# A change to a kernel

A Trainium2 kernel in Tile. Each change is traced through the code before it is run; then its result is given, and at the end why.

## The inputs

From the reference program:

~~~python
D_MODEL = 1024
BATCH = 1
SEQ = 512
DEPTH = 2
CTX_LEN = 256
GRID_W = 64
N_MIXERS = 2
EXPAND = 2
D_INNER = EXPAND * D_MODEL
HG_DK = 128
HG_HEADS = D_INNER // HG_DK
HG_DV = D_INNER // HG_HEADS
HG_CHUNK = 32
HG_IN_COLS = 5 * D_INNER
DA_HEADS = 16
DA_DQK = 64
DA_DV = 2 * DA_DQK
DA_IN_COLS = 4 * D_INNER
Q_BLOCK = 128
ROPE_THETA = 10000.0
EPS = 1e-6
N_HGRN_LAYERS = (DEPTH + N_MIXERS - 1) // N_MIXERS
N_DIFF_LAYERS = DEPTH // N_MIXERS
kernel_name = "hybrid_hgrn2_diffattn_dit_block"
F32 = jnp.float32
_drawn_inputs = setup_inputs
def setup_inputs(seed: int = 0) -> dict:
    key = jax.random.key(seed)
    ks = jax.random.split(key, 20)
    def nrm(k, shape, s):
        return jax.random.normal(k, shape, F32) * s
    return {
        "x": nrm(ks[0], (BATCH, SEQ, D_MODEL), 1.0),
        "c": nrm(ks[1], (BATCH, D_MODEL), 1.0),
        "ctx": nrm(ks[2], (BATCH, CTX_LEN, D_MODEL), 1.0),
        "c_ctx": nrm(ks[3], (D_MODEL,), 1.0),
        "w_ada": nrm(ks[4], (DEPTH, D_MODEL, 3 * D_MODEL), 0.5 * D_MODEL ** -0.5),
        "b_ada": nrm(ks[5], (DEPTH, 3 * D_MODEL), 0.01),
        "norm_g": 1.0 + nrm(ks[6], (DEPTH, D_MODEL), 0.02),
        "hg_w_in": nrm(ks[7], (N_HGRN_LAYERS, D_MODEL, HG_IN_COLS), D_MODEL ** -0.5),
        "hg_lb_logits": nrm(ks[8], (N_HGRN_LAYERS + 1, 2, D_INNER), 0.5),
        "hg_norm_g": 1.0 + nrm(ks[9], (N_HGRN_LAYERS, D_INNER), 0.02),
        "hg_w_out": nrm(ks[10], (N_HGRN_LAYERS, D_INNER, D_MODEL), D_INNER ** -0.5),
        "da_w_in": nrm(ks[11], (N_DIFF_LAYERS, D_MODEL, DA_IN_COLS), D_MODEL ** -0.5),
        "da_lam_q1": nrm(ks[12], (N_DIFF_LAYERS, DA_DQK), 0.1),
        "da_lam_k1": nrm(ks[13], (N_DIFF_LAYERS, DA_DQK), 0.1),
        "da_lam_q2": nrm(ks[14], (N_DIFF_LAYERS, DA_DQK), 0.1),
        "da_lam_k2": nrm(ks[15], (N_DIFF_LAYERS, DA_DQK), 0.1),
        "da_subln_g": 1.0 + nrm(ks[16], (N_DIFF_LAYERS, DA_DV), 0.02),
        "da_w_out": nrm(ks[17], (N_DIFF_LAYERS, D_INNER, D_MODEL), D_INNER ** -0.5),
        "final_g": 1.0 + nrm(ks[18], (D_MODEL,), 0.02),
    }
def setup_inputs(seed=0):
    import zlib
    import numpy as np
    out = dict(_drawn_inputs(seed))
    spreads = {}
    factors = {'b_ada': 5.284,
     'norm_g': 8.0,
     'hg_lb_logits': 7.32,
     'hg_norm_g': 8.0,
     'da_lam_q1': 7.422,
     'da_lam_k1': 2.989,
     'da_lam_q2': 64.0,
     'da_lam_k2': 6.757,
     'da_subln_g': 39.297,
     'final_g': 8.403}
    for name, (base, spread) in spreads.items():
        noise = np.random.default_rng([zlib.crc32(name.encode()), seed]).standard_normal(out[name].shape)
        drawn = base * np.exp(spread * noise) if base else spread * noise
        out[name] = __import__('jax').numpy.asarray(drawn.astype(out[name].dtype))
    for name, factor in factors.items():
        out[name] = (out[name] * factor).astype(out[name].dtype)
    return out
~~~

## The kernel

This version passes the check below. Parts that the changes do not touch are left out, as marked.

~~~python
import math
from collections import defaultdict
from contextlib import ExitStack
import numpy as np
import concourse.bacc as _bacc
import concourse.bass as bass
import concourse.tile as tile
from concourse import mybir
from concourse._compat import with_exitstack
from concourse.bass_utils import run_bass_kernel_spmd
from concourse.masks import make_identity
F32 = mybir.dt.float32
# ... lines 13 to 16 left out
AX = mybir.AxisListType
PSUM = bass.MemoryType.PSUM
DRAM = bass.MemoryType.DRAM
P = 128
D = 1024
KT = D // P
# ... lines 23 to 25 left out
LAT = 512
TOK = CTX + LAT
# ... lines 28 to 30 left out
LAMBDA_INIT = 0.8 - 0.6 * math.exp(-0.3)
RSQRT_SEED = 0x5F3759DF
SLOTS = {"bg": 2, "ps": 3, "pt": 1, "raw": 4, "raw0": 12, "w": 4, "y": 2, "q": 2, "FK": 2, "Q": 2, "t3": 3, "AD": 2,
         "A": 1, "S": 1, "KT": 2, "v": 2, "gate": 1, "hf": 2, "xgc": 2, "xnc": 2, "resc": 1, "jkc": 1, "hfc": 2,
# ... lines 35 to 37 left out
class Order:
# ... lines 39 to 45 left out
    def spawn(self, gen, prio, t=0.0):
        self.seq += 1
        pr = {"gen": gen, "prio": prio, "t": t, "seq": self.seq, "op": None, "eng": None}
        self.procs.append(pr)
        self.advance(pr)
    def advance(self, pr):
        while True:
# ... lines 53 to 58 left out
            kind = pr["op"][0]
            if kind == "op":
                return
            if kind == "wait":
# ... lines 63 to 65 left out
            elif kind == "acquire":
# ... lines 67 to 72 left out
            elif kind == "release":
                self.free[pr["op"][1]].append(pr["t"])
                self.dirty = True
            elif kind == "set":
                self.events[pr["op"][1]] = pr["t"] + pr["op"][2]
                self.dirty = True
            elif kind == "spawn":
                op = pr["op"]
                pr["op"] = None
                self.spawn(op[1], op[2], pr["t"])
# ... lines 83 to 118 left out
def dve(n, fn, ops=1, fast=False):
    return ("op", "DVE", n / (1920.0 if fast else 960.0) + 0.07 * ops, fn, True)
def act(n, fn, ops=1, extra=0.0):
    return ("op", "ACT", n / 1200.0 + 0.11 * ops + extra, fn, True)
def dma(nbytes, fn):
    return ("op", "DMA", nbytes / 360e3, fn, False)
def wait(ev):
    return ("wait", ev)
# ... lines 127 to 132 left out
def spawn(gen, prio):
    return ("spawn", gen, prio)
PR_EVAC, PR_SPLIT, PR_CHAIN, PR_FILL, PR_LOAD = 0, 1, 2, 3, 4
RAW = ("raw", "raw0")
class Unit:
    count = 0
    def __init__(self, src, shape, kind, after=None):
        self.src, self.shape, self.kind, self.after = src, shape, kind, after
        self.slots = [kind]
        self.raw = self.H = self.L = None
        Unit.count += 1
        self.id = Unit.count
    def ready(self):
        return ("ld" if self.kind in RAW else "W", self.id)
@with_exitstack
def tile_kernel(ctx: ExitStack, tc: tile.TileContext, a: dict, out: bass.AP):
    nc = tc.nc
    order = Order()
    const = ctx.enter_context(tc.tile_pool(name="const", bufs=1))
    hpool = ctx.enter_context(tc.tile_pool(name="h", bufs=1))
    wpool = ctx.enter_context(tc.tile_pool(name="w", bufs=2))
    tiny = ctx.enter_context(tc.tile_pool(name="tiny", bufs=4))
# ... lines 155 to 157 left out
    yT1_d = dram.tile([DI, LAT], F32, name="yT1_d")
    x1_d = dram.tile([LAT, D], F32, name="x1_d")
    ident = const.tile([P, P], F32, name="ident")
    make_identity(nc, ident)
    hH = [hpool.tile([P, KT, n], F32R, name=f"hH{i}") for i, n in enumerate((LAT, CTX))]
    hL = [hpool.tile([P, KT, n], F32R, name=f"hL{i}") for i, n in enumerate((LAT, CTX))]
# ... lines 164 to 169 left out
    def rsqrt(ss, n, inv):
        def t(nm, dt=F32):
            return tiny.tile([P, n], dt, name="rs_" + nm, tag=f"rs_{nm}{n}", bufs=2)
        v, sd, h, u, r = t("v"), t("s", I32), t("h"), t("u"), t("r")
        nc.vector.tensor_scalar(v, ss, inv, EPS, op0=ALU.mult, op1=ALU.add)
        nc.vector.tensor_scalar(sd, v.bitcast(I32), 1, None, op0=ALU.logical_shift_right)
        nc.vector.tensor_scalar(sd, sd, -1, RSQRT_SEED, op0=ALU.mult, op1=ALU.add)
        nc.vector.tensor_scalar(h, v, -0.5, None, op0=ALU.mult)
        cur = sd.bitcast(F32)
        for _ in range(3):
            nc.vector.tensor_tensor(u, cur, cur, op=ALU.mult)
            nc.vector.tensor_tensor(u, u, h, op=ALU.mult)
            nc.vector.scalar_tensor_tensor(r, u, 1.5, cur, op0=ALU.add, op1=ALU.mult)
# ... lines 183 to 185 left out
    units = []
    ypool = {}
    def unit_load(u):
        tag = "raw0" if u.kind == "raw0" else "raw"
        pool = spool if u.kind == "raw0" else wpool
        u.raw = pool.tile([P] + u.shape, F32, name="raw", tag=tag, bufs=SLOTS[tag])
        nc.sync.dma_start(out=u.raw, in_=u.src())
    def unit_h(u):
        if u.kind == "w":
# ... lines 195 to 203 left out
    def loader():
        for u in units:
            if u.after is not None:
                yield wait(u.after)
            yield acquire("raw0" if u.kind == "raw0" else "raw")
            yield dma(size(u) * 4 * P, lambda u=u: unit_load(u))
            yield setev(("ld", u.id), size(u) * 4 * P / 360e3 + 2.0)
    def split_h():
        for u in units:
            if u.kind in RAW:
                continue
            yield wait(("ld", u.id))
            if u.kind == "y":
# ... lines 217 to 221 left out
    def split_l():
        for u in units:
            if u.kind in RAW:
# ... lines 225 to 232 left out
    def piece(us, body):
        pieces.append((us, body))
        if us[0].kind in RAW:
            held.append([LATE, us])
            return
        units.extend(us)
        for h in held:
            h[0] -= len(us)
        while held and held[0][0] <= 0:
            units.extend(held.pop(0)[1])
    def use(us, body):
        for u in us:
            if u.kind not in RAW:
                yield wait(u.ready())
        yield from body()
        for u in us:
            if u.kind not in RAW:
                yield release(u.kind)
    def fill():
        for us, body in pieces:
            yield from use(us, body)
# ... lines 254 to 258 left out
    def proj_T(unit, parts, layer):
        n = KT * 3
        def step(kt):
            for k, (W, hh) in enumerate(((unit.H, hH), (unit.H, hL), (unit.L, hH))):
# ... lines 263 to 265 left out
        cost = sum(3 * (0.002 + (LAT if r == 0 else CTX) / 2400.0) for _, r in parts)
# ... lines 267 to 271 left out
    def proj_N(acc, us, t, layer):
# ... lines 273 to 276 left out
        def step(kts):
            for kt in kts:
                un, k = us[kt // 4], kt % 4
                for j, (hh, W) in enumerate(((hH, un.H), (hH, un.L), (hL, un.H))):
# ... lines 281 to 297 left out
    lvl_mask = const.tile([P, 5, 32], I32, name="lvl_mask")
    nc.gpsimd.dma_start(out=lvl_mask, in_=a["lvl_mask"])
    vT = const.tile([P, P], F32, name="vT")
    vT2 = const.tile([P, 40], F32, name="vT2")
    sil = const.tile([P, KT, 32], F32, name="sil")
    lb = const.tile([P, 2, NH], F32, name="lb")
    omlb = const.tile([P, 2, NH], F32, name="omlb")
    AB = const.tile([P, 2, 2, KT], F32, name="AB")
    gRow = const.tile([P, 512], F32, name="gRow")
    gate = const.tile([P, 2, D], F32, name="gate")
    def setup_params():
# ... lines 309 to 311 left out
        nc.vector.tensor_copy(out=vT2[:, 0:33], in_=tp[:, P:P + 33])
        nc.vector.memset(sil, 0.0)
        sgm = tiny.tile([P, 16], F32, name="sgm")
        nc.scalar.activation(out=sgm, in_=vT2[:, 0:16], func=AF.Sigmoid)
        nc.vector.tensor_tensor(out=sil[:, :, 0:2], in0=vT2[:, 0:16].rearrange("p (r k) -> p k r", r=2),
                                in1=sgm.rearrange("p (r k) -> p k r", r=2), op=ALU.mult)
        nc.vector.tensor_copy(out=vT, in_=tp[:, 0:P])
        m = tiny.tile([P, 32], F32, name="lbm")
        e = tiny.tile([P, 2, 32], F32, name="lbe")
# ... lines 321 to 324 left out
        nc.vector.tensor_tensor(out=m, in0=e[:, 0], in1=e[:, 1], op=ALU.add)
        nc.vector.reciprocal(out=m, in_=m)
        lbf = lb.rearrange("p d h -> p (d h)")
        nc.vector.tensor_tensor(out=lbf, in0=e[:, 0], in1=m, op=ALU.mult)
        nc.vector.tensor_scalar(omlb.rearrange("p d h -> p (d h)"), lbf, -1.0, 1.0, op0=ALU.mult, op1=ALU.add)
    def ada_block(layer, b):
        w = a["w_ada"][layer]
        kind = "raw" if layer else "raw0"
        us = [Unit(lambda c=c, h=h: w[512 * h:512 * h + 512, c * D + 256 * b:c * D + 256 * b + 256]
                   .rearrange("(k p) c -> p k c", p=P), [4, 256], kind) for h in range(2) for c in range(2)]
        st = {}
        def mm(kts):
            for kt in kts:
                for c in range(2):
                    for j in range(2):
                        g = 64 * c + 32 * j
                        nc.tensor.matmul(st["acc"][g:g + 32, 0:P], sil[:, kt, :],
                                         us[2 * (kt // 4) + c].raw[:, kt % 4, j * P:j * P + P],
                                         start=(kt == 0), stop=(kt == KT - 1), skip_group_check=True,
                                         tile_position=(0, g))
        def evac():
            st["row"] = tiny.tile([P, P], F32, name="ada_row", tag="ada_row", bufs=1)
            nc.scalar.copy(out=st["row"], in_=st["acc"][:, 0:P])
        def finish():
# ... lines 349 to 351 left out
            for r in range(2):
                for c in range(2):
                    nc.vector.tensor_tensor(out=AB[:, r, 1 - c, ks], in0=tpv[:, c, :, r], in1=bT[:, c, ks], op=ALU.add)
                nc.vector.scalar_tensor_tensor(out=AB[:, r, 0, ks], in0=AB[:, r, 0, ks], scalar=1.0,
                                               in1=vT[:, 48 + 8 * layer + 2 * b:50 + 8 * layer + 2 * b],
                                               op0=ALU.add, op1=ALU.mult)
        def tail():
            yield act(P, evac)
            yield pe(0.107, lambda: nc.tensor.transpose(st["acc"][:, P:2 * P], st["row"], ident))
            yield dve(0, finish, ops=12)
            yield release("ps")
            yield setev(("AB", layer, b))
        def body():
            yield acquire("ps")
            st["acc"] = ps()
            for h in range(2):
                for u in us[2 * h:2 * h + 2]:
# ... lines 369 to 371 left out
                yield release(kind)
                yield release(kind)
            yield spawn(tail(), PR_EVAC)
        return us, body
    def ada_gate(layer, j, rows):
        us = [Unit(lambda k2=k2: a["w_ada"][layer, 256 * k2:256 * k2 + 256, 2 * D + 512 * j:2 * D + 512 * j + 512]
                   .rearrange("(k p) c -> p k c", p=P), [2, 512], "raw") for k2 in range(4)]
        st = {}
        def mm(m):
            for g in range(4):
                kt = 4 * m + g
                nc.tensor.matmul(st["acc"][32 * g:32 * g + 32], sil[:, kt, :], us[kt // 2].raw[:, kt % 2, :],
# ... lines 384 to 387 left out
        def bcast(i, r):
            sel = tiny.tile([P, 1], F32, name="sel", tag="sel")
            nc.vector.tensor_tensor(out=sel, in0=ident[:, r:r + 1], in1=ident[:, 2:3], op=ALU.add)
            for g in range(1, 4):
                nc.vector.tensor_tensor(out=sel, in0=sel, in1=ident[:, 32 * g + r:32 * g + r + 1], op=ALU.add)
            gp = ps()
            nc.tensor.matmul(gp, sel.broadcast_to([P, P]), gRow, start=True, stop=True)
            nc.scalar.copy(out=gate[:, i, 512 * j:512 * j + 512], in_=gp)
        def tail():
# ... lines 397 to 400 left out
            for i, r in enumerate(rows):
                yield acquire("ps")
                yield dve(0, lambda: None, ops=1)
# ... lines 404 to 406 left out
            yield setev(("gate", layer, j))
        def body():
            yield acquire("ps")
            st["acc"] = ps()
            for m in range(2):
                for u in us[2 * m:2 * m + 2]:
# ... lines 413 to 416 left out
            yield spawn(tail(), PR_EVAC)
        return us, body
# ... lines 419 to 422 left out
    def h_tile(xn, t0, r, kt, tmp, tag, layer):
# ... lines 424 to 427 left out
        def tr():
            st["tp"] = {"bg": bg, "pt": pt, "ps": ps}[bank]()
            for t, x in enumerate(xn):
                nc.tensor.transpose(st["tp"][:, t * P:(t + 1) * P], x[:, kt * P:(kt + 1) * P], ident)
        def modulate():
            st["hf"] = tmp.tile([P, w], F32, name="hf", tag=tag, bufs=SLOTS[tag])
            nc.vector.tensor_scalar(st["hf"], st["tp"][:, 0:w], AB[:, r, 0, kt:kt + 1], AB[:, r, 1, kt:kt + 1],
                                    op0=ALU.mult, op1=ALU.add)
# ... lines 436 to 448 left out
        else:
            yield acquire(tag)
            yield dve(w, modulate, ops=2)
# ... lines 452 to 458 left out
    xin = spool.tile([P, NT, D], F32, name="xin")
# ... lines 460 to 463 left out
    junk = spool.tile([P, D], F32, name="junk")
    setup_params()
    for h in range(3):
        for t in (2 * h, 2 * h + 1):
            norm_stats(xin[:, t], ss0[:, t:t + 1], junk, pin=True)
        r0 = rsqrt(ss0[:, 2 * h:2 * h + 2], 2, 1.0 / D)
        for i in range(2):
            t = 2 * h + i
            nc.vector.tensor_scalar(xin[:, t], xin[:, t], r0[:, i:i + 1], None, op0=ALU.mult)
    for e, t in (("DMA", 13.0), ("ACT", 17.5), ("DVE", 21.5), ("PE", 9.0)):
        order.clock[e] = t
    def h_start():
        for kt in range(KT):
            yield wait(("AB", 0, kt // 2))
            for r, ts in ((1, range(2)), (0, range(2, NT))):
                yield spawn(h_tile([xin[:, t] for t in ts], 0, r, kt, spool, "hf", 0), PR_EVAC)
# ... lines 480 to 488 left out
    def tok0(p, name, base):
        us = units_N(w0, base + p * 256)
        def evac(acc, ts):
# ... lines 492 to 496 left out
            else:
                yield act(n * 256, lambda: nc.scalar.activation(out=dv, in_=pv, func=AF.Sigmoid))
                yield dve(n * 256, lambda: nc.vector.tensor_tensor(out=dv, in0=pv, in1=dv, op=ALU.mult))
# ... lines 500 to 502 left out
        def body():
# ... lines 504 to 506 left out
            for ts in ((0, 1, 2, 3), (4, 5)):
                yield acquire("bg")
                acc = bg()
                for i, t in enumerate(ts):
                    yield from proj_N(acc[:, i * 256:i * 256 + 256], us, t, 0)
                yield spawn(evac(acc, ts), PR_EVAC)
        piece(us, body)
    def feat0(n, unit, name, split=False):
        st = heads[n]
        def q_evac(acc):
# ... lines 517 to 520 left out
            yield dve(TOK, lambda: nc.vector.tensor_tensor(out=q, in0=acc, in1=q, op=ALU.mult))
            yield release("bg")
            yield setev(("q", n))
        def z_evac(acc, d, banks):
# ... lines 525 to 539 left out
            yield dve(TOK, lambda: nc.vector.tensor_scalar(f, f, om, lb[:, d, n:n + 1], op0=ALU.mult, op1=ALU.add),
                      ops=2, fast=True)
            yield dve(TOK, lambda: nc.vector.tensor_scalar(k, k, om, None, op0=ALU.mult), ops=2, fast=True)
            yield setev(("z", n, d))
        def body_split():
# ... lines 545 to 551 left out
            yield spawn(z_evac([(c, slice(0, CTX)), (l, slice(CTX, TOK))], 1, ["ps", "ps"]), PR_EVAC)
        def body():
            yield acquire("bg")
            acc = bg()
            yield from proj_T(unit, [(acc[:, CTX:LAT], 1), (acc[:, LAT:2 * LAT], 0)], 0)
            run = acc[:, CTX:2 * LAT]
            evac = q_evac(run) if name == "q" else z_evac([(run, slice(0, TOK))], 0 if name == "zf" else 1, ["bg"])
            yield spawn(evac, PR_EVAC)
        return [unit], body_split if split else body
    FEATS = (("q", 0), ("zf", DI), ("zb", 2 * DI))
    def scan(n):
# ... lines 563 to 571 left out
        def init_q():
            s["Q"] = sc.tile([P, 2, TOK], F32, name="Q", tag="Q", bufs=SLOTS["Q"])
            nc.vector.tensor_tensor(out=s["Q"], in0=st["q"][:, None, :].broadcast_to([P, 2, TOK]), in1=st["F"],
                                    op=ALU.mult)
        def init_ks():
            s["ks"] = sc.tile([P, TOK], F32, name="ks", tag="t3", bufs=SLOTS["t3"])
            nc.vector.tensor_tensor(out=s["ks"], in0=st["K"][:, 0], in1=st["K"][:, 1], op=ALU.add)
# ... lines 579 to 606 left out
        def grow_q(li):
            z, nb = 1 << li, TOK >> li
            nc.vector.tensor_tensor(out=blocks(s["Q"], li), in0=blocks(s["Q"], li),
                                    in1=view(s["T", li], 1, [[nb - 1, 2], [2, nb // 2], [0, z]]), op=ALU.mult)
        def grow_k(li):
            z, nb = 1 << li, TOK >> li
            nc.vector.tensor_tensor(out=blocks(st["K"], li), in0=blocks(st["K"], li),
                                    in1=view(s["T", li], nb + 1, [[-(nb + 1), 2], [2, nb // 2], [0, z]]), op=ALU.mult)
        def grow_t(li):
# ... lines 616 to 620 left out
            nc.vector.tensor_tensor(out=T2, in0=view(T, 0, [[nb, 2], [2, nb // 2]]),
                                    in1=view(T, 1, [[nb, 2], [2, nb // 2]]), op=ALU.mult)
        def keys():
            s["T", 0] = st["F"]
            for li in range(7):
# ... lines 626 to 629 left out
                else:
                    yield wait(ev("lv", li))
# ... lines 632 to 667 left out
        def fine():
# ... lines 669 to 671 left out
            yield act(4 * 192, expand, ops=4)
            yield release("AD")
            yield setev(ev("A", 0))
        def coarse(k, fn, n, ops):
            yield wait(ev("A", 0))
            yield act(n, fn, ops=ops)
# ... lines 678 to 681 left out
        def key_tr(g):
            s["pt"] = pt((2, 2, P))
            for i, k in enumerate(groups[g]):
# ... lines 685 to 698 left out
        def state_mm(g):
            v = pair["v"][:, :, cols]
            s["sp"] = ps((2, 2, P))
            for i, k in enumerate(groups[g]):
# ... lines 703 to 705 left out
        def state_up(g, acc):
# ... lines 707 to 709 left out
            for i, k in enumerate(groups[g]):
                for d in range(2):
# ... lines 712 to 714 left out
                    else:
                        nc.vector.scalar_tensor_tensor(out=S[:, d, k], in0=S[:, d, k - 1],
                                                       scalar=s["T", 7][:, 1 - d, c:c + 1], in1=acc[:, i, d],
                                                       op0=ALU.mult, op1=ALU.add)
        before = ({1: 0, 2: 1, 3: 2, 4: 3, 5: 4}, {0: 0, 5: 1, 4: 2, 3: 3, 2: 4})
        def outputs(grp, first):
            v = pair["v"][:, :, cols]
            po = ps((3, P))
            for i, c in enumerate(grp):
# ... lines 724 to 727 left out
                for k, (l, r) in enumerate(terms):
# ... lines 729 to 731 left out
        def squares(grp):
            if "ss" not in s:
                s["ss"] = tiny.tile([P, NT], F32, name="ss", tag="ss6")
# ... lines 735 to 739 left out
        def gated():
            sg = pair["gate"][:, :, cols]
            s["y"] = sc.tile([P, NT, P], F32, name="y", tag="t3", bufs=SLOTS["t3"])
            for c in range(NT):
                nc.vector.scalar_tensor_tensor(out=s["y"][:, c], in0=s["o", c], scalar=s["r"][:, c:c + 1],
                                               in1=sg[:, c], op0=ALU.mult, op1=ALU.mult)
# ... lines 746 to 749 left out
        def y_copy(lo, hi):
            if lo == 0:
                s["yT"] = sc.tile([P, TOK], F32, name="yT", tag="t3", bufs=SLOTS["t3"])
            nc.scalar.activation(out=s["yT"][:, lo * P:hi * P], in_=s["pt"][:, 0:(hi - lo) * P], func=AF.Copy,
                                 scale=vT2[:, 16 + n:17 + n])
        def kept(t, k):
            return t[1][:, 3 * k:3 * k + 3].rearrange("p a b -> p (a b)")
        def y_high(lo, hi):
            nc.scalar.activation(out=kept(hH, n - KEEP)[:, lo * P:hi * P], in_=s["pt"][:, 0:(hi - lo) * P],
                                 func=AF.Copy, scale=vT2[:, 16 + n:17 + n])
        def y_low(lo, hi):
            sl = slice(lo * P, hi * P)
            nc.vector.scalar_tensor_tensor(out=kept(hL, n - KEEP)[:, sl], in0=s["pt"][:, 0:(hi - lo) * P],
                                           scalar=vT2[:, 16 + n:17 + n], in1=kept(hH, n - KEEP)[:, sl].bitcast(F32),
                                           op0=ALU.mult, op1=ALU.subtract)
        def readout():
            yield act(768, lambda: squares(s["grp"][1]), ops=3, extra=0.3)
            yield dve(RSQRT, norm)
            yield wait(("gate", n // 2))
            yield acquire("t3")
            yield dve(TOK, gated, ops=6)
            yield release("ps")
            yield release("ps")
            if n % 2:
                yield release("gate")
# ... lines 775 to 792 left out
        def main():
# ... lines 794 to 797 left out
            yield spawn(keys(), PR_CHAIN)
# ... lines 799 to 820 left out
            yield spawn(fine(), PR_CHAIN)
# ... lines 822 to 825 left out
            yield setev(ev("lv", 5))
            yield spawn(coarse(1, out32, 768, 4), PR_CHAIN)
# ... lines 828 to 833 left out
            yield setev(ev("lv", 6))
            yield spawn(coarse(2, out64, 768, 2), PR_CHAIN)
# ... lines 836 to 840 left out
            yield spawn(key_tokens(), PR_CHAIN)
            yield wait(ev("T", 7))
            yield acquire("S")
            for g in range(3):
# ... lines 845 to 849 left out
                yield dve(256 * len(groups[g]), lambda: state_up(g, acc), ops=2 * len(groups[g]))
# ... lines 851 to 854 left out
            s["grp"] = ((2, 1, 0), (5, 4, 3))
            yield acquire("ps")
            yield pe(7 * 0.218, lambda: outputs(s["grp"][0], 1))
            yield acquire("ps")
            yield spawn(sq0(), PR_CHAIN)
            yield pe(9 * 0.218, lambda: outputs(s["grp"][1], 0))
            yield release("Q")
            yield release("A")
            yield release("S")
            if n % 2:
                yield release("v")
            yield wait(ev("sq0"))
            yield from readout()
            yield setev(("scanned", n))
        def sq0():
            yield act(384, lambda: squares(s["grp"][0]), ops=3, extra=0.3)
            yield setev(ev("sq0"))
        return main()
    def out_proj(layer, yT_d, w_out, tiles, acc_fn, res, finish, phase):
        st = {}
        w = len(tiles) * P
        def kept(t, kt):
            if layer:
                return t[0][:, kt - KEEP]
            return t[1][:, 3 * (kt - KEEP):3 * (kt - KEEP) + 3].rearrange("p a b -> p (a b)")
        def mm(kt, yu, wu, i, js=(0, 1)):
            if yu is None:
                tl = slice((tiles[0] + i) * P, (tiles[0] + i + 1) * P)
                yH, yL = kept(hH, kt)[:, tl], kept(hL, kt)[:, tl]
            else:
                tl = slice(i * P, (i + 1) * P)
                yH, yL = yu.H[:, kt % 4, tl], yu.L[:, kt % 4, tl]
            for k, (yy, W) in enumerate(((yH, wu.H), (yH, wu.L), (yL, wu.H))):
                for j in js:
                    nc.tensor.matmul(st["acc"][i][j], yy, W[:, 512 * j:512 * j + 512],
                                     start=(kt == 0 and k == 0), stop=(kt == NH - 1 and k == 2))
        def alloc(i):
            st.setdefault("acc", {})[i] = acc_fn[i]()
        yu, rest = None, []
        for kt in range(NH):
            us = []
            if kt >= KEEP:
                yu = None
            elif kt % 4 == 0:
                k2 = min(kt + 4, KEEP)
                yu = Unit(lambda kt=kt, k2=k2: yT_d[kt * P:k2 * P, tiles[0] * P:tiles[0] * P + w]
                          .rearrange("(k p) t -> p k t", p=P), [k2 - kt, w], "y", after=(f"y{layer}", k2 - 1))
                yu.phase, yu.slots = phase, {"scan": ["FK"], "att": ["Ks", "S1"]}.get(phase, ["y"])
                us.append(yu)
            wu = Unit(lambda kt=kt: w_out[kt * P:(kt + 1) * P, :], [D], "w")
            us.append(wu)
            def body(kt=kt, yu=yu, wu=wu):
                if yu is None:
                    yield wait((f"y{layer}", kt))
                else:
                    yield wait(yu.ready())
                for i in range(len(tiles)):
                    if kt == 0:
                        for r in res[i]:
                            yield acquire(r)
# ... lines 915 to 920 stand in the diff
            else:
                pieces.append(([wu], body))
        def done(kt, yu):
            if yu and kt in (3, 7, 11, KEEP - 1):
                for q in yu.slots:
                    yield release(q)
        def last():
            for i in range(len(tiles)):
                final = i == len(tiles) - 1
                for js in ((0,), (1,)) if final and layer and tiles[-1] == 3 else ((0, 1),):
                    for kt, yu, wu in rest:
                        if i == 0:
                            yield wait((f"y{layer}", kt) if yu is None else yu.ready())
                            yield wait(wu.ready())
                        yield pe(3 * len(js) * 0.216, lambda: mm(kt, yu, wu, i, js))
                        if final and js[-1] == 1:
                            yield release("w")
                            yield from done(kt, yu)
                    for j in js:
                        yield setev(("acc", layer, tiles[i], j))
                    if i == 0:
                        yield spawn(finish(tiles, st["acc"], res), PR_EVAC)
        pieces.append(([], last))
    def big_acc():
        t = bg()
        return [t[:, 0:512], t[:, 512:1024]]
    def small_acc():
        return [ps(), ps()]
    def finish0(tiles, acc, res):
        r = 1 if tiles[0] == 0 else 0
        row = (tiles[0] - 2 + 2 * r) * P
        src = a["ctx"] if r else a["x"]
        if r:
            yield wait("octx")
            pool, tags = env["octx"], {k: k + "c" for k in ("xg", "xn", "res", "jk", "hf")}
        else:
            pool, tags = env["sc"], {"xg": "v", "xn": "Q", "res": "S", "jk": "gate", "hf": "KT"}
        def buf(k):
            return pool.tile([P, D], F32, name=k, tag=tags[k], bufs=SLOTS[tags[k]])
        for j in range(2):
            yield wait(("gate", 0, j))
        ss = tiny.tile([P, 2], F32, name="ss2", tag="ss2")
        xs, xn, st = [], [], {}
        for i in range(2):
            yield acquire(tags["xg"])
            xs.append(buf("xg"))
            nc.gpsimd.dma_start(out=xs[i], in_=src[0, row + i * P:row + i * P + P])
        yield setev(("xg", tiles[0]), 3.5)
        yield wait(("xg", tiles[0]))
        def gated(i):
            t = st["t"] = buf("res")
            for j in range(2):
                sl = slice(512 * j, 512 * j + 512)
                nc.vector.tensor_tensor(out=t[:, sl], in0=acc[i][j], in1=gate[:, r, sl], op=ALU.mult)
        def stats(i):
            norm_stats(xs[i], ss[:, i:i + 1], buf("jk"))
            if not r:
                nc.gpsimd.dma_start(out=x1_d[row + i * P:row + i * P + P], in_=xs[i])
        for i in range(2):
            yield wait(("acc", 0, tiles[i], 1))
            yield acquire(tags["res"])
            yield dve(1024, lambda: gated(i), ops=2)
            for q in res[i]:
                yield release(q)
            yield dve(1024, lambda: nc.vector.tensor_tensor(out=xs[i], in0=xs[i], in1=st["t"], op=ALU.add))
            yield release(tags["res"])
            yield acquire(tags["jk"])
            yield act(1024, lambda: stats(i), extra=0.2)
            yield release(tags["jk"])
        def norm():
            st["r"] = rsqrt(ss, 2, 1.0 / D)
        def scaled(i):
            xn.append(buf("xn"))
            nc.vector.tensor_scalar(xn[i], xs[i], st["r"][:, i:i + 1], None, op0=ALU.mult)
        yield dve(RSQRT, norm)
        for i in range(2):
            yield acquire(tags["xn"])
            yield dve(1024, lambda: scaled(i), ops=2, fast=True)
            yield release(tags["xg"])
        for b in range(KT // 2):
            yield wait(("AB", 1, b))
        for kt in range(KT):
            yield spawn(h_tile(xn, row // P, r, kt, pool, tags["hf"], 1), PR_CHAIN)
        for kt in range(KT):
            yield wait(("h", 1, r, 0 if r else (tiles[0] - 2) // 2, kt))
        for i in range(2):
            yield release(tags["xn"])
        yield setev(("done0", tiles[0]))
    w1 = a["da_w_in"][0]
    aheads = [{} for _ in range(NH)]
# ... lines 1011 to 1036 stand in the diff
    def tok1(p, name, base):
        us = units_N(w1, base + p * 256)
        tiles = range(NT) if name == "v1" else range(2, NT)
        def evac(acc, i):
            yield wait("early" if name == "sg" else "att")
            pool = env["ea"] if name == "sg" else env.get("at")
            dst = apairs[p].get(name)
            if dst is None:
                dst = apairs[p][name] = pool.tile([P, len(tiles), 256], F32, name=name, tag=name,
                                                       bufs=SLOTS[name])
            yield act(512, lambda: nc.scalar.copy(out=dst[:, i:i + 2], in_=acc))
            yield release("ps")
            if i + 2 == len(tiles):
                if name == "sg":
                    yield act(1024, lambda: nc.scalar.activation(out=dst, in_=dst, func=AF.Silu), extra=2.6)
                yield setev((name, p))
        def body():
            yield acquire(name)
            for i in range(0, len(tiles), 2):
                yield acquire("ps")
                acc = ps((2, 256))
                for k in range(2):
                    yield from proj_N(acc[:, k], us, tiles[i + k], 1)
                yield spawn(evac(acc, i), PR_EVAC)
        piece(us, body)
    def rope(acc, dst=None):
        at = env["ea"]
        s = {}
        def first():
            s["raw"] = at.tile([P, LAT], F32, name="rraw", tag="rraw")
            nc.scalar.copy(out=s["raw"], in_=acc)
        def shuffle():
            s["sw"] = at.tile([P, LAT], F32, name="rsw", tag="rsw")
            nc.vector.stream_shuffle(s["sw"], s["raw"], swap)
        def cos():
            nc.vector.tensor_tensor(out=s["raw"], in0=s["raw"], in1=lc["cos"], op=ALU.mult)
        def sin():
            nc.vector.tensor_tensor(out=s["sw"], in0=s["sw"], in1=lc["sin"], op=ALU.mult)
        def add():
            dst["x"] = s["raw"] if "into" not in dst else dst["into"]
            nc.vector.tensor_tensor(out=dst["x"], in0=s["raw"], in1=s["sw"], op=ALU.add)
        yield acquire("rr")
        yield act(LAT, first)
        yield release("ps")
        for f in (shuffle, cos, sin, add):
            yield dve(LAT, f)
    def feat1_k(n):
        unit = unit_T(w1, DI + n * P)
        st = aheads[n]
        s = {}
        def lat_evac(acc):
            yield wait("att")
            yield acquire("k")
            s["k"] = env["at"].tile([P, TOK], F32, name="k", tag="k", bufs=SLOTS["k"])
            yield setev(("kt", n))
            yield from rope(acc, {"into": s["k"][:, CTX:TOK]})
            yield release("rr")
            yield setev(("klat", n))
        def hi():
            Ks = st["K"] = env["at"].tile([P, 2, TOK], F32R, name="Ks", tag="Ks", bufs=SLOTS["Ks"])
            nc.scalar.copy(out=Ks[0:64, 0], in_=s["k"][0:64])
# ... lines 1098 to 1102 left out
        def ctx_evac(acc):
# ... lines 1104 to 1108 left out
            yield act(2 * TOK, hi, ops=2)
            yield dve(2 * TOK, lo, ops=2)
            yield release("k")
            yield setev(("K", n))
        def body():
# ... lines 1114 to 1116 left out
            yield spawn(lat_evac(acc), PR_EVAC)
# ... lines 1118 to 1120 left out
            yield spawn(ctx_evac(acc2), PR_EVAC)
        piece([unit], body)
    def feat1_q(n):
        unit = unit_T(w1, n * P)
        st = aheads[n]
        def evac(acc):
# ... lines 1127 to 1130 left out
            def hi():
                S = st["S"] = env["ea"].tile([P, 2, LAT], F32R, name="S", tag="S1", bufs=SLOTS["S1"])
# ... lines 1133 to 1136 left out
            def lo():
                qL = st["qL"] = lc["qL"][n % SLOTS["qL"]]
                for h in range(2):
                    hp = slice(64 * h, 64 * h + 64)
                    nc.vector.scalar_tensor_tensor(out=qL[hp, h], in0=q[hp], scalar=0.125,
                                                   in1=st["S"][hp, h].bitcast(F32), op0=ALU.mult, op1=ALU.subtract)
            yield acquire("S1")
            yield act(4 * LAT, hi, ops=4)
            yield acquire("qL")
            yield dve(2 * LAT, lo, ops=2)
            yield release("rr")
            yield setev(("qq", n))
        def body():
# ... lines 1150 to 1152 left out
            yield spawn(evac(acc), PR_EVAC)
        piece([unit], body)
    def attention(n):
# ... lines 1156 to 1168 left out
        def rowmax(qt, h):
            if h == 0:
                s["nm", qt] = tiny.tile([P, 2], F32, name="nm", tag="nm")
            if "sums" not in s:
                s["sums"] = tiny.tile([P, 4, 2], F32, name="sums", tag="sums")
            nc.vector.tensor_reduce(out=s["nm", qt][:, h:h + 1], in_=s["sc", qt, h][:, :, 0:384], axis=AX.XY,
                                    op=ALU.max, negate=True)
        def expo(qt, h):
            e = s["E", qt, h] = env["at"].tile([P, 2, 384], F32, name="E", tag=f"E{h}", bufs=SLOTS["E"])
            nc.scalar.activation(out=e, in_=s["sc", qt, h][:, :, 0:384], func=AF.Exp, bias=s["nm", qt][:, h:h + 1],
                                 accum_out=s["sums"][:, qt, h:h + 1])
        def combine(qt):
            sums = s["sums"][:, qt]
            rc = tiny.tile([P, 1], F32, name="rc", tag="rc")
            nc.vector.reciprocal(out=rc, in_=sums[:, 1:2])
            nc.vector.scalar_tensor_tensor(out=rc, in0=rc, scalar=lc["neglam"], in1=sums[:, 0:1],
                                           op0=ALU.mult, op1=ALU.mult)
            nc.vector.scalar_tensor_tensor(out=s["E", qt, 0], in0=s["E", qt, 1], scalar=rc, in1=s["E", qt, 0],
                                           op0=ALU.mult, op1=ALU.add)
# ... lines 1188 to 1192 left out
        def a_copy(qt, lo, hi):
            if lo == 0:
                s["aT", qt] = env["at"].tile([P, NT, P], F32, name="aT", tag="aT", bufs=SLOTS["aT"])
# ... lines 1196 to 1209 left out
        def tail(qt):
            for h in range(2):
                yield wait(ev("e", qt, h))
            yield dve(TOK, lambda: combine(qt), ops=5)
# ... lines 1214 to 1229 left out
        def squares():
            s["ss"] = tiny.tile([P, 4], F32, name="ss4", tag="ss4")
            jk = env["at"].tile([P, P], F32, name="jk", tag="jk", bufs=1)
            for t in range(4):
                nc.scalar.activation(out=jk, in_=s["o"][:, t], func=AF.Square, accum_out=s["ss"][:, t:t + 1])
        def norm():
            ss = s["ss"]
            rs = tiny.tile([P, 4], F32, name="rs0", tag="rs0")
            nc.vector.reciprocal(out=rs, in_=s["sums"][:, :, 0])
            for _ in range(2):
                nc.vector.tensor_tensor(out=ss, in0=ss, in1=rs, op=ALU.mult)
            s["r"] = rsqrt(ss, 4, 1.0 / P)
            nc.vector.tensor_tensor(out=s["r"], in0=s["r"], in1=rs, op=ALU.mult)
        def gated():
            s["y"] = env["at"].tile([P, 4, P], F32, name="y", tag="y1")
            for t in range(4):
                nc.vector.scalar_tensor_tensor(out=s["y"][:, t], in0=s["o"][:, t], scalar=s["r"][:, t:t + 1],
                                               in1=pair["sg"][:, t, cols], op0=ALU.mult, op1=ALU.mult)
# ... lines 1248 to 1251 left out
        def y_copy():
            yT = env["at"].tile([P, LAT], F32, name="yT", tag="y1")
            nc.scalar.activation(out=yT, in_=s["pt"], func=AF.Copy, scale=lc["gsub"])
            nc.gpsimd.dma_start(out=yT1_d[n * P:(n + 1) * P, :], in_=yT)
        def y_high():
            nc.scalar.activation(out=hH[0][:, n - KEEP], in_=s["pt"], func=AF.Copy, scale=lc["gsub"])
        def y_low():
            nc.vector.scalar_tensor_tensor(out=hL[0][:, n - KEEP], in0=s["pt"], scalar=lc["gsub"],
                                           in1=hH[0][:, n - KEEP].bitcast(F32), op0=ALU.mult, op1=ALU.subtract)
        def main():
# ... lines 1262 to 1265 left out
            for qt in range(4):
                if qt >= 2:
                    yield wait(ev("o", qt - 2))
                yield spawn(half(qt, 0), PR_CHAIN)
                yield spawn(half(qt, 1), PR_CHAIN)
                yield spawn(tail(qt), PR_CHAIN)
# ... lines 1272 to 1281 left out
            yield act(512, squares, ops=4, extra=0.4)
            yield dve(RSQRT + 400, norm)
            yield wait(("sg", n // 2))
            yield dve(512, gated, ops=4)
# ... lines 1286 to 1300 left out
    def finish1(tiles, acc, res):
        yield wait("opool1")
        for j in range(2):
            yield wait(("gate", 1, j))
        opool = env["opool"]
        halves = (slice(0, 512), slice(512, 1024))
        def tail(i, xg, t):
            ss = tiny.tile([P, 2], F32, name="ss1", tag="ss1")
            jk = opool.tile([P, D], F32, name="jk1", tag="jk1")
            rt = opool.tile([P, D], F32, name="rt", tag="rt")
            o = opool.tile([P, D], F32, name="fin", tag="fin")
            st = {}
            def gated(j, sl):
                nc.vector.tensor_tensor(out=rt[:, sl], in0=acc[i][j], in1=gate[:, 0, sl], op=ALU.mult)
            def residual(sl):
                nc.vector.tensor_tensor(out=xg[:, sl], in0=xg[:, sl], in1=rt[:, sl], op=ALU.add)
# ... lines 1317 to 1320 left out
            def scale(sl):
                nc.vector.tensor_tensor(out=rt[:, sl], in0=xg[:, sl], in1=env["fg"][:, sl], op=ALU.mult)
            def norm():
                nc.vector.tensor_tensor(out=ss[:, 0:1], in0=ss[:, 0:1], in1=ss[:, 1:2], op=ALU.add)
                st["r"] = rsqrt(ss[:, 0:1], 1, 1.0 / D)[:, 0:1]
            def last0():
                sl = halves[0]
                nc.vector.tensor_scalar(o[:, sl], rt[:, sl], st["r"], None, op0=ALU.mult)
# ... lines 1329 to 1333 left out
            for j, sl in enumerate(halves):
# ... lines 1335 to 1340 left out
                yield spawn(stats(j, sl), PR_EVAC)
# ... lines 1342 to 1349 left out
        for i, t in enumerate(tiles):
            xg = opool.tile([P, D], F32, name="xg1", tag="xg1", bufs=4)
            nc.gpsimd.dma_start(out=xg, in_=x1_d[t * P:(t + 1) * P])
            yield spawn(tail(i, xg, t), PR_EVAC)
    first = [unit_T(w0, base) for _, base in FEATS]
    start_ada = [ada_block(0, b) for b in range(4)]
    for b in range(4):
        units.extend(start_ada[b][0])
        if b == 0:
            units.extend(first)
    assert not held
    head0 = [feat0(0, u, name, split=name == "zb") for (name, _), u in zip(FEATS, first)]
    tok0(0, "v", 3 * DI)
    for n in range(NH):
        if n % 2 == 0 and n < NH - 2:
            tok0(n // 2, "gate", 4 * DI)
        if n + 1 < NH:
            for i, (name, base) in enumerate(FEATS):
                piece(*feat0(n + 1, unit_T(w0, base + (n + 1) * P), name))
                if i == 0 and n in (7, 8):
                    piece(*ada_gate(0, n - 7, (0, 1)))
                if i == 1 and 9 <= n <= 12:
                    piece(*ada_block(1, n - 9))
            if n % 2 and n < NH - 3:
                tok0((n + 1) // 2, "v", 3 * DI)
    tok0(NH // 2 - 1, "v", 3 * DI)
    tok0(NH // 2 - 1, "gate", 4 * DI)
    for g in ((2, 3), (4, 5), (0, 1)):
        out_proj(0, yT0_d, a["hg_w_out"][0], g, [big_acc, big_acc], [["bg"], ["bg"]], finish0, "scan")
    feat1_q(0)
    tok1(0, "sg", 3 * DI)
    feat1_q(1)
    feat1_k(0)
    tok1(0, "v1", 2 * DI)
    feat1_k(1)
    for n in range(NH):
        if n in (4, 5):
            piece(*ada_gate(1, n - 4, (0,)))
        if n + 2 < NH:
            feat1_k(n + 2)
            feat1_q(n + 2)
            if n % 2 == 0:
                tok1((n + 2) // 2, "v1", 2 * DI)
            else:
                tok1((n + 1) // 2, "sg", 3 * DI)
    out_proj(1, yT1_d, a["da_w_out"][0], (0, 1), [small_acc, big_acc], [["ps", "ps"], ["bg"]], finish1, "att")
    out_proj(1, yT1_d, a["da_w_out"][0], (2, 3), [big_acc, small_acc], [["bg"], ["ps", "ps"]], finish1, "opool1")
    def then(name, us, body):
        yield from use(us, body)
        yield setev(name)
    def fill0():
        for i in range(3):
            yield spawn(then(f"first{i}", *head0[i]), PR_FILL)
        for i in range(3):
            yield wait(f"first{i}")
        yield from fill()
    def start_main():
        for us, body in start_ada:
            yield from use(us, body)
    order.spawn(h_start(), PR_EVAC)
    order.spawn(loader(), PR_LOAD)
    order.spawn(split_h(), PR_SPLIT)
    order.spawn(split_l(), PR_SPLIT)
    order.spawn(start_main(), PR_CHAIN)
    order.spawn(fill0(), PR_FILL)
    order.run()
    assert "h0" in order.events
    start.close()
    l0 = ExitStack()
    sc = env["sc"] = l0.enter_context(tc.tile_pool(name="scan", bufs=2, reuse_waits="tile"))
    def y_tiles(pool, tags, bufs=2):
# ... lines 1421 to 1426 stand in the diff
    assert ("scanned", NH - 1) in order.events
    l0.close()
    l1 = ExitStack()
    ea = env["ea"] = l1.enter_context(tc.tile_pool(name="early", bufs=2, reuse_waits="tile"))
    oc = ExitStack()
    env["octx"] = oc.enter_context(tc.tile_pool(name="octx", bufs=2, side="right", reuse_waits="tile"))
    setup_l1(ea)
    order.events["octx"] = 0.0
    order.events["early"] = 0.0
    order.run()
    assert ("done0", 0) in order.events
    oc.close()
    at = env["at"] = l1.enter_context(tc.tile_pool(name="att", bufs=2, reuse_waits="tile"))
    order.events["att"] = 0.0
    ypool["att"] = lambda shape: [pool.tile([P] + shape, F32R, name="y" + t, tag=t, bufs=SLOTS[t])
                                  for pool, t in ((at, "Ks"), (ea, "S1"))]
    for n in range(NH):
        order.spawn(attention(n), PR_CHAIN)
    order.run()
    assert ("y1", NH - 1) in order.events
    l1.close()
    op1 = env["opool"] = ctx.enter_context(tc.tile_pool(name="out1", bufs=2, reuse_waits="tile"))
    ypool["opool1"] = y_tiles(op1, ("yH", "yL"))
    fg = env["fg"] = op1.tile([P, D], F32, name="fg", bufs=1)
    nc.gpsimd.dma_start(out=fg, in_=a["final_g"].partition_broadcast(P))
    order.events["opool1"] = 0.0
    order.run()
    assert not order.procs
def constants():
    ax, grid = 32, 64
    inv = (1.0 / (10000.0 ** (np.arange(0, ax, 2, dtype=np.float32) / np.float32(ax)))).astype(np.float32)
    t = np.arange(LAT)
    pos = np.stack([t // grid, t % grid]).astype(np.float32)
    cos = np.zeros((P, LAT), np.float32)
    sin = np.zeros((P, LAT), np.float32)
    for d in range(P):
        dd = d % 64
        ang = (pos[dd // 32] * inv[dd % 16]).astype(np.float32).astype(np.float64)
        cos[d] = np.cos(ang)
        sin[d] = np.sin(ang) * (-1.0 if dd % 32 < 16 else 1.0)
    j = (np.arange(P) % 32)[:, None]
    i = np.arange(32)[None, :]
    x = j ^ i
    mask = np.stack([((x >> lv) == 1).astype(np.int32) for lv in range(5)], axis=1)
    return {"rope_cos": cos, "rope_sin": sin, "lvl_mask": np.ascontiguousarray(mask)}
NAMES = ("x", "c", "ctx", "c_ctx", "w_ada", "b_ada", "norm_g", "hg_w_in", "hg_lb_logits", "hg_norm_g", "hg_w_out",
         "da_w_in", "da_lam_q1", "da_lam_k1", "da_lam_q2", "da_lam_k2", "da_subln_g", "da_w_out", "final_g")
def kernel(**inputs):
    arrays = {n: np.ascontiguousarray(np.asarray(inputs[n])) for n in NAMES}
    arrays.update(constants())
    nc = _bacc.Bacc("TRN2", target_bir_lowering=False, num_devices=1, dynamic_dma_scratch_size=8192)
    aps = {n: nc.dram_tensor(n, v.shape, mybir.dt.from_np(v.dtype), kind="ExternalInput").ap()
           for n, v in arrays.items()}
    out = nc.dram_tensor("out_0_dram", (1, LAT, D), F32, kind="ExternalOutput").ap()
    with tile.TileContext(nc) as tc:
        tile_kernel(tc, aps, out)
    r = run_bass_kernel_spmd(nc, [arrays], core_ids=[0])
    return r.results[0]["out_0_dram"]
~~~

## The check

Each version is built for the chip and then run in the instruction-level simulator with its race detector on. The run must end, and the outputs must be finite and agree with the reference within bounds. A version can fail by a data race, a semaphore race, a deadlock, NaN or inf, wrong values, a read of memory that it has not written, or a refusal by the build. The simulator fills memory that was never written with NaN and refuses most reads of bytes that still belong to an earlier tile. Tile gives a tile its slot at its first write; tiles of one tag take their slots in the order in which the code first writes them, while other ready work may be reordered; a deadlock over slots is found when the kernel is built. The race detector takes semaphore waits and drains, with what follows from them, as order. Queue order serves between TensorE's matmuls and transposes, except in the row-tile case below; on another engine it does not order a compute instruction's write after an earlier compute instruction's read, whatever the distance. It also counts as data races, when nothing orders them, two engines on one PSUM bank and 32-partition quadrant, reads included; two matmuls from different row tiles of one tiling mode into one bank and quadrant; and two Pool instructions in which different Q7 cores both read or both write the same 16 partitions, the cores being counted from each operand's start partition. A wait on an engine's compute instruction covers its earlier compute instructions. Most reads of SBUF or PSUM bytes last written under another tensor's name are refused, padding included.

## Change 1, to the kernel above

~~~diff
--- before.py
+++ after.py
@@ -915,6 +915,8 @@
                         alloc(i)
                     yield pe(6 * 0.216, lambda i=i: mm(kt, yu, wu, i))
                 yield from done(kt, yu)
+            if len(us) == 2 and units and units[-1].kind == "w":
+                units.insert(len(units) - 1, us.pop(0))
             units.extend(us)
             if kt >= NH - SLOTS["w"]:
                 rest.append((kt, yu, wu))
@@ -1011,26 +1013,34 @@
     apairs = [{} for _ in range(NH // 2)]
     swap = [i ^ 16 for i in range(32)]
     lc = {}
+    def tables_l1():
+        lc["cos"] = const.tile([P, LAT], F32, name="cosT")
+        lc["sin"] = const.tile([P, LAT], F32, name="sinT")
+        lamv = tiny.tile([P, 4, 64], F32, name="lamv", tag="lamv", bufs=1)
+        for t in (lc["cos"], lc["sin"], lamv[:, 0], lamv[:, 1], lamv[:, 2], lamv[:, 3]):
+            nc.vector.tensor_copy(out=t[:, 0:1], in_=gate[:, 1, D - 1:D])
+        nc.gpsimd.dma_start(out=lc["cos"], in_=a["rope_cos"])
+        nc.gpsimd.dma_start(out=lc["sin"], in_=a["rope_sin"])
+        for i, nm in enumerate(("da_lam_q1", "da_lam_k1", "da_lam_q2", "da_lam_k2")):
+            nc.gpsimd.dma_start(out=lamv[:, i], in_=a[nm][0].partition_broadcast(P))
+        lams = const.tile([P, 2], F32, name="lams")
+        neglam = lc["neglam"] = const.tile([P, 1], F32, name="neglam")
+        gsub = lc["gsub"] = const.tile([P, 1], F32, name="gsub")
+        lv = lamv.rearrange("p (a b) d -> p a b d", b=2)
+        nc.vector.tensor_tensor(out=lv[:, :, 0], in0=lv[:, :, 0], in1=lv[:, :, 1], op=ALU.mult)
+        nc.vector.tensor_reduce(out=lams, in_=lv[:, :, 0], axis=AX.X, op=ALU.add)
+        nc.vector.tensor_scalar(gsub, vT2[:, 32:33], 1.0 - LAMBDA_INIT, None, op0=ALU.mult)
+        lc["lams"] = lams
+    def early_tables():
+        yield wait(("scanned", 8))
+        yield dma(1, lambda: None)
+        tables_l1()
     def setup_l1(at):
-        lc["cos"] = at.tile([P, LAT], F32, name="cosT", bufs=1)
-        lc["sin"] = at.tile([P, LAT], F32, name="sinT", bufs=1)
         lc["qL"] = [at.tile([P, 2, LAT], F32R, name=f"qL{i}", bufs=1) for i in range(SLOTS["qL"])]
         for qL in lc["qL"]:
             for h in range(2):
                 nc.vector.memset(qL[64 * (1 - h):64 * (1 - h) + 64, h].bitcast(F32), 0.0)
-        nc.gpsimd.dma_start(out=lc["cos"], in_=a["rope_cos"])
-        nc.gpsimd.dma_start(out=lc["sin"], in_=a["rope_sin"])
-        lamv = at.tile([P, 4, 64], F32, name="lamv", tag="rraw")
-        for i, nm in enumerate(("da_lam_q1", "da_lam_k1", "da_lam_q2", "da_lam_k2")):
-            nc.gpsimd.dma_start(out=lamv[:, i], in_=a[nm][0].partition_broadcast(P))
-        lamp = at.tile([P, 2, 64], F32, name="lamp", tag="rsw")
-        lams = at.tile([P, 2], F32, name="lams", bufs=1)
-        neglam = lc["neglam"] = at.tile([P, 1], F32, name="neglam", bufs=1)
-        gsub = lc["gsub"] = at.tile([P, 1], F32, name="gsub", bufs=1)
-        lv = lamv.rearrange("p (a b) d -> p a b d", b=2)
-        nc.vector.tensor_tensor(out=lamp, in0=lv[:, :, 0], in1=lv[:, :, 1], op=ALU.mult)
-        nc.vector.tensor_reduce(out=lams, in_=lamp, axis=AX.X, op=ALU.add)
-        nc.vector.tensor_scalar(gsub, vT2[:, 32:33], 1.0 - LAMBDA_INIT, None, op0=ALU.mult)
+        lams, neglam = lc["lams"], lc["neglam"]
         nc.scalar.activation(out=lams, in_=lams, func=AF.Exp)
         nc.vector.scalar_tensor_tensor(out=neglam, in0=lams[:, 1:2], scalar=-LAMBDA_INIT, in1=lams[:, 0:1],
                                        op0=ALU.add, op1=ALU.subtract)
@@ -1421,6 +1431,7 @@
         return lambda shape: [pool.tile([P] + shape, F32R, name="y" + t, tag=t, bufs=bufs) for t in tags]
     ypool["scan"] = y_tiles(sc, ("F", "K"))
     order.events["scan"] = 0.0
+    order.spawn(early_tables(), PR_LOAD)
     for n in range(NH):
         order.spawn(scan(n), PR_CHAIN)
     order.run()
~~~

### Trace

1. Hunks in order.
 - `out_proj`: a y unit is inserted before the last `"w"` unit in `units`. This alters the order of `loader`, `split_h` and `split_l`.
 - `tables_l1`/`early_tables`: `cosT`, `sinT`, `lams`, `neglam`, `gsub` go to `const`, and `lamv` to `tiny`, behind `wait(("scanned", 8))`. One-column copies from `gate[:, 1, D-1:D]` precede the loads. `lamp` is dropped.
 - `setup_l1`: keeps the `qL` memsets and the Exp/`neglam` steps.
 - Spawn: `early_tables` is started in the scan phase.

2. Python side of the insertion. `us.pop(0)` removes the y unit from the list that `units.extend(us)` then extends with `wu` alone. `body` receives `yu` and `wu` as defaults, and `pieces` and `rest` use the same objects. No unit is lost or doubled.

3. First group of layer 0. The unit before it is the second weight unit of `tok0(7, "gate")`, or a held raw unit. In the first case the y unit of kt 0..3 goes before that gate unit. Its `after` is `("y0", 3)`, and head 3 needs only gate pair 1, so the loader wait is met. `split_h` needs one `FK` slot before it splits the gate unit, and heads 14 and 15 wait for gate pair 7 only in `readout`. Does a scan release `FK` before `readout`? That line is left out, so nothing is concluded from it.

4. Middle trips of a layer 0 group. The order becomes y4..7, w3, w4, w5, w6, y8..11, w7. y8..11 needs the `FK` slot that y0..3 gives back in `done` at kt = 3, whose w3 is already split. The third y unit comes before w11 and needs the release at kt = 7, whose w7 is earlier. The next group's y0..3 goes before w15 and needs the release at kt = 11, whose w11 is earlier. No cycle appears in the ledger.

5. What is `KEEP`? In layer 0 `kept` takes `3 * (kt - KEEP)` to `+3` out of 8 rows of `hH[1]`, so `kt - KEEP` is at most 1 and `KEEP` is at least 14. `done` names 3, 7, 11 and `KEEP - 1`. So kt = 12 and 13 at least read a y unit. `rest` takes `kt >= NH - SLOTS["w"]` = 16 - 4 = 12, so `last` reads that y unit's tiles.

6. First group of layer 1, phase `"att"`. The preceding piece is `tok1(7, "sg")`, since n = 13 is odd, so y0..3 goes before the second sg unit. It needs `Ks` and `S1`. Heads 14 and 15 need pair 7 of sg only at `wait(("sg", n // 2))`, near the end of `main`. The releases of `Ks` and `S1` are left out; no fault is shown here.

7. Second group of layer 1, phase `"opool1"`. At its kt = 0, `units[-1]` is w15 of the group on tiles (0, 1), kind `"w"`. So the order becomes w14, y0..3 of the second group, w15 of the first. That y unit has `yu.phase = "opool1"` and slots `["y"]`.

8. Can `split_h` pass that y unit early? Its branch is partly left out. Yet `ypool["opool1"]` is assigned only after `op1` is made, which follows `l1.close()`, and `order.events["opool1"] = 0.0` comes later still. Its destination tiles cannot exist sooner. `split_h` is one generator walking `units` in order, so w15's high part is also split only after `l1.close()`.

9. Does the run before the close notice? Its only assert is `("y1", NH - 1) in order.events`. That event comes from `attention`, which does not read w15, so no printed assert stops the build there.

10. `last` of the first group, by hand. With i = 0 it issues kt = 12, 13, 14, then stops at `yield wait(wu.ready())` for kt = 15. The trip i = 1, which reads `yu.H[:, kt % 4, tl]` and `yu.L[...]` for kt = 12 and 13 at columns 128..255, is reached only after w15 is ready, therefore in the final `order.run()`.

11. Where do `yu.H` and `yu.L` live? `ypool["att"]` makes them from `at` tag `Ks` and `ea` tag `S1`. Both pools belong to `l1`, closed in step 8. Then `out1` is opened and its `fg` is loaded by `nc.gpsimd.dma_start(out=fg, ...)`, all traced before the i = 1 matmuls. y0..3 of the second group is also written into `out1` before w15 is split.

12. What does this do? Before the change w15 preceded the `"opool1"` y unit, so `last` could issue all its matmuls while `att` and `early` were open; of the first group only `finish1` waited for `opool1`. Now operands are read after their pools are given up and their space offered to other names. If the close frees the bytes, the read meets another tensor's data and is refused. If the release waits for late accessors, the scheduler might order it safely, or it might reject the late use. That builder behaviour is not settled by the printed lines.

13. Tables: is `gate[:, 1, D-1:D]` written before its copy? Its writer is `bcast(1, r)` of `ada_gate(0, 1)`, placed at n = 8 after `feat0(9)` q. `early_tables` waits for `("scanned", 8)`. Scan 8 waits for `("gate", 4)`, a two-part event of `tok0`, and not for `("gate", 0, 1)`. Fill probably runs ahead of scan 8, but no printed wait orders the two. A read of unwritten `gate` remains possible.

14. Remaining table operands. The copies are `[P, 1]` SBUF to SBUF on VectorE, and the DMAs then overwrite all 512 or 64 columns, so the column placed there disappears under a tracked write. `lamv` is filled in four parts before `lv` is multiplied; the in-place output is exactly in0, with one element per position. `tensor_reduce` runs along the free axis, as the Trainium skill requires of VectorE. `gsub` reads `vT2[:, 32:33]`, copied in `setup_params`. `neglam` is written in `setup_l1` before attention. If `early_tables` has run by the end of the scan phase, `lc["lams"]` exists; scan 8 is certain to have finished by the assert on scan 15.

15. Space. `cosT` and `sinT` add 2048 bytes each per partition and `lamv` 1024, now live in the scan phase, plus small tiles. The scan total cannot be formed from the printed lines.

16. Weighing. The strongest finding is steps 7 to 12: the first y unit of phase `opool1` blocks w15, so `last` reads `Ks` and `S1` tiles after `l1.close()`. The emission order is certain; only the way Tile answers is open. Step 13 is a possible second fault of the same kind. The forecast is a read of bytes that no longer belong to the tile named, with a build deadlock or refusal as the nearest alternatives.

Verdict before the run: it reads memory that it has not written, or goes out of bounds (chance of passing: 27 in 100).

### Result

The version read memory that it had not written, or went out of bounds.

~~~text
RuntimeError: Attempt to read data for sbuf tensor gate_105 (id: 21) accessed memory that's uninitialized
~~~

## Trying a fix

Step 13 found it: `gate_105` (id: 21) is the const `gate`, whose column `gate[:, 1, D-1:D]` the copies in `tables_l1` read behind `("scanned", 8)` alone. The repair must order them after `ada_gate(0, 1)`, whose tail sets `("gate", 0, 1)`; no other printed read of it lacks that wait.

~~~diff
--- before.py
+++ after.py
@@ -1034,4 +1034,5 @@
     def early_tables():
         yield wait(("scanned", 8))
+        yield wait(("gate", 0, 1))
         yield dma(1, lambda: None)
         tables_l1()
~~~

`finish0` already relies on the same event, so the wait can be met, and the copies are then emitted after the broadcast that writes the column; Tile orders them by that write. No space is added. The failing version built, so slots and space held, though the tables now come at another point. The late reads of steps 7 to 12 remain: Tile makes overlapping first writes wait for the last use, which probably keeps them safe. Chance of passing: 77 in 100.

The patched version passed the check.

The pass confirms that the copies came too early for the write of `gate`. It does not test the kept `units.insert` lines alone, and the patched version was not run on a chip. The patch cures the fault and keeps the change whole; the tables may only be traced later. If "no other printed read of it" means all of `gate`, it is too wide: `finish1` reads row 0 behind `("gate", 1, j)`.

## Why change 1 failed

Tile builds a dependency from accesses already traced, so a read traced before its writer has nothing to wait for; that unwritten memory may as a rule not be read comes from the check. Before the change `setup_l1` did not read `gate`, and `finish0` and `finish1` wait for its events first.

By the code, only the checker objects: each copied column 0 is overwritten by the DMA that loads that tile before any use, so stale bytes would not reach a result (not run on a chip).

The trace in hindsight. The outcome was forecast from a wrong main cause. Step 13 had the true one, "no printed wait orders the two", but step 16 ranked it below "The strongest finding is steps 7 to 12". Step 13's guess "Fill probably runs ahead of scan 8" did not hold for this piece.

Step 4 is false in "The third y unit comes before w11": y8..11 is the third and stands before w7, needing the release at kt = 3; the fourth stands before w11 and needs the release at kt = 7.

The patched version keeps the `units.insert` lines, so the late reads of steps 7 to 12 and the orders of steps 3, 4 and 6 do not fail this check. Step 13's fault is gone there; step 15's space fits. Steps 3, 6, 8 and 12 rested on left-out lines or on unknown builder behaviour.

To carry over. When a change adds a read of a shared tile to a separately spawned generator, find the event set after that exact slice is written and check that the generator waits for it, or for an event that can only come after it; a later-sounding event such as a finished scan does not order the read unless it depends on that write.
